# A change to a kernel

A Trainium2 kernel in raw Bass. Each change is traced through the code before it is run; then its result is given, and at the end why.

## The inputs

From the reference program:

~~~python
D_MODEL = 1024
BATCH = 1
SEQ = 512
DEPTH = 1
GRID_W = 64
CTX_LEN = 256
MIX_WIDTH = D_MODEL
RWKV_WIDTH = MIX_WIDTH // 2
HEAD_SIZE = 64
RWKV_HEADS = RWKV_WIDTH // HEAD_SIZE
FNET_WIDTH = MIX_WIDTH - RWKV_WIDTH
FNET_GROUPS = 8
FNET_GROUP_W = FNET_WIDTH // FNET_GROUPS
DECAY_LORA = 64
ICLR_LORA = 64
GATE_LORA = 128
N_DIR = 2
SHIFT_WIDTH = 3 * RWKV_WIDTH + N_DIR * (DECAY_LORA + ICLR_LORA + GATE_LORA)
IN_WIDTH = SHIFT_WIDTH + FNET_WIDTH
N_EXPERTS = 32
TOP_K = 4
D_FF = D_MODEL
SWIGLU_LIMIT = 7.0
SWIGLU_ALPHA = 1.702
EXPERT_BLOCK = 128
DEEPNORM_ALPHA = (2.0 * DEPTH) ** 0.25
DEEPNORM_BETA = (8.0 * DEPTH) ** -0.25
LN_EPS = 1e-5
GN_EPS = 64e-5
DEPTH_2 = 2
HEAD_DIM = 64
Q_BLOCK = 128
ROPE_THETA = 10000.0
EPS = 1e-6
NSA_HEADS = 8
NSA_KV_GROUPS = 2
NSA_CMP_LEN = 32
NSA_CMP_STRIDE = 16
NSA_CMP_HIDDEN = 128
NSA_SEL_LEN = 64
NSA_SEL_TOPK = 16
NSA_WINDOW = 512
FORCE_SCORE = 1e9
NSA_WIDTH = NSA_HEADS * HEAD_DIM
NSA_KV_WIDTH = NSA_KV_GROUPS * HEAD_DIM
def setup_inputs(seed=0):
    out = dict(first_inputs(seed))
    for name, value in second_inputs(seed + 1).items():
        if name != "x":
            out[name + "_2"] = value
    return out
def setup_inputs(seed=0):
    import zlib
    import numpy as np
    out = dict(_drawn_inputs(seed))
    spreads = {}
    factors = {'c_ctx': 2.88,
     'b_ada': 3.591,
     'w2_decay': 8.0,
     'a0': 3.39,
     'a2_iclr': 3.948,
     'r_k': 7.457,
     'k_k': 5.135,
     'k_a': 5.708,
     'gn_g': 8.0,
     'gn_b': 8.0,
     'b_fno': 8.0,
     'b_router': 8.0,
     'b1': 8.0,
     'b2': 8.0,
     'norm_g_2': 3.075,
     'mem_norm_g_2': 8.0,
     'nsa_q_norm_2': 8.0,
     'nsa_k_norm_2': 8.0,
     'cmp_pe_k_2': 8.0,
     'cmp_pe_v_2': 4.24,
     'fox_q_norm_2': 8.0,
     'fox_k_norm_2': 8.0,
     'mem_q_norm_2': 8.0,
     'mem_k_norm_2': 8.0}
    for name, (base, spread) in spreads.items():
        noise = np.random.default_rng([zlib.crc32(name.encode()), seed]).standard_normal(out[name].shape)
        drawn = base * np.exp(spread * noise) if base else spread * noise
        out[name] = __import__('jax').numpy.asarray(drawn.astype(out[name].dtype))
    for name, factor in factors.items():
        out[name] = (out[name] * factor).astype(out[name].dtype)
    return out
~~~

## The kernel

This version passes the check below. Parts that the changes do not touch are left out, as marked.

~~~python
from contextlib import ExitStack, contextmanager
import numpy as np
import concourse.bass as bass
from concourse import mybir
F32 = mybir.dt.float32
F32R = mybir.dt.float32r
I32 = mybir.dt.int32
U32 = mybir.dt.uint32
ALU = mybir.AluOpType
ACT = mybir.ActivationFunctionType
AX_X = mybir.AxisListType.X
P = 128
# ... lines 13 to 41 left out
              ((896, 1024), (1152, 1280), (1280, 1304), (3352, 3360)), ((2840, 3352),))
ROW_PLACE = ((0, 0), (0, 512), (0, 1024), (0, 1536), (0, 2048), (1, 0), (1, 288))
SILU_PIECES = ((1304, 1816), (3360, 3872), (4384, 4896))
NCMP = 31
RING = 20
LATE_SLOTS = 4
EARLY = 9
RING_AT = 229344 - RING * 8192
MAXB = 64
def constants():
    p = np.arange(P)[:, None]
    f = np.arange(P)[None, :]
    same = (p // CH) == (f // CH)
    small = {
        "ident": p == f,
        "upto": p <= f,
        "before": p < f,
        "ones": np.ones((P, P)),
        "iota": np.broadcast_to(f, (P, P)),
        "causal": np.where(f <= p, 0.0, NEG),
        "edges": np.broadcast_to(64.0 * np.arange(1, 9)[None, :], (P, 8)),
        "token": P * np.arange(TT)[None, :] + p - SEQ,
        "lane": 2 * (SEQ + p % 64) + p // 64,
        "headrow": (p % 32) == np.arange(8)[None, :],
        "halves": (p // 64) == (f // 64),
        "eye32": (p % E) == np.arange(E)[None, :],
        "tie": np.broadcast_to(np.arange(E)[None, :] / 64.0, (P, E)),
        "turn": np.broadcast_to((23 * np.arange(E) % E)[None, :], (P, E)),
    }
    lane, step = p % CH, np.arange(CH)[None, :]
    mixing = {
        "headones": same,
        "dirs": np.concatenate([lane < step, lane <= step, lane > step, lane >= step], 1),
        "restart": np.broadcast_to(np.arange(ALLT) % CH != 0, (P, ALLT)),
        "eye2": lane == step,
        "row0": np.broadcast_to(p % 32 == 0, (P, P)),
    }
    for b in (1, 2, 4, 8, 16, 32):
        pair = (lane // (2 * b)) == (step // (2 * b))
        low = pair & ((lane // b) % 2 == 1) & ((step // b) % 2 == 0)
        up = pair & ((lane // b) % 2 == 0) & ((step // b) % 2 == 1)
        mixing[f"near{b}"] = np.concatenate([low, up], 1)
        mixing[f"turned{b}"] = np.concatenate([up, low], 1)
    t = np.arange(SEQ)
    n = np.arange(32)
    ok = (n[None, :] < NCMP) & (n[None, :] * 16 + 31 <= t[:, None])
    def rows(a):
        return a.reshape(TT, P, -1).transpose(1, 0, 2).reshape(P, -1)
    small["cmpok"] = rows(ok)
    small["cmpadd"] = rows(np.where(ok, 0.0, NEG))
    half = 32
    ang = t[:, None].astype(np.float32) * (np.float32(10000.0) ** (-np.arange(half, dtype=np.float32) / half))
    small["cos"] = rows(np.cos(ang))
    small["sin"] = rows(np.sin(ang))
    k = 2 * np.pi * ((t[:, None] * t[None, :]) % SEQ) / SEQ
    j = np.arange(CH)
    q = 2 * np.pi * ((j[:, None] * j[None, :]) % CH) / CH
    norm = 1.0 / np.sqrt(SEQ * CH)
    big = {
        "dftc": rows(np.cos(k)),
        "dfts": rows(np.sin(k)),
        "chc": np.kron(np.eye(2), np.cos(q) * norm),
        "chs": np.kron(np.eye(2), -np.sin(q) * norm),
    }
    common = sum(a.shape[1] for a in small.values())
    small.update(mixing)
    def pack(tables):
        at, where, parts = 0, {}, []
        for name, a in tables.items():
            a = np.asarray(a, np.float32)
            where[name] = (at, a.shape[1])
            at += a.shape[1]
            parts.append(a)
        return np.ascontiguousarray(np.concatenate(parts, 1)), where
    return pack(small), pack(big), common
(SMALL, SMALL_AT), (BIG, BIG_AT), COMMON = constants()
class Chain:
    def __init__(self, eng, sem):
        self.eng, self.sem, self.n = eng, sem, 0
    def __call__(self, ins):
# ... lines 122 to 136 stand in the diff
    shape[axis] = n
    return ap.to_broadcast(shape)
def turn(nc, bank, ident, groups):
    with stage(nc, "turned", "evac_v", "evac_a") as (block, turned, evac_v, evac_a):
        @block.tensor
        def _(pe):
            for g, (srcs, _) in enumerate(groups):
                if g >= 4:
                    pe.wait_ge(evac_v if g % 2 == 0 else evac_a, (g - 4) // 2 + 1)
                at = 0
                for s in srcs:
                    n, m = s.shape[0], s.shape[1]
                    last = pe.transpose(bank[g % 4][0:m, at:at + n], s, ident[0:n, 0:n])
                    at += n
                last.then_inc(turned, 1)
        def copies(eng, g):
            dst = groups[g][1]
            return dst, bank[g % 4][0:dst.shape[0], 0:dst.size() // dst.shape[0]]
        @block.vector
        def _(dve):
            for g in range(0, len(groups), 2):
                dve.wait_ge(turned, g + 1)
                dst, src = copies(dve, g)
                dve.tensor_copy(dst, src if dst.ndim == 2 else src.rearrange("p (a b) -> p a b", a=dst.shape[1])).then_inc(evac_v, 1)
        @block.scalar
        def _(act):
            for g in range(1, len(groups), 2):
                act.wait_ge(turned, g + 1)
                dst, src = copies(act, g)
                act.activation(dst, src if dst.ndim == 2 else src.rearrange("p (a b) -> p a b", a=dst.shape[1]), ACT.Copy).then_inc(evac_a, 1)
def front(nc, A, ps, T, Q, ring, first_weights, H, spill):
    S = T["s"]
    nq = 4
    ada_names = [f"ada_in{i}" for i in range(len(ring))]
    with stage(nc, *ada_names, "lat_in", "ctx_in", "tab_in", "col_in", "ln_in", "c_in", "w_first", "sig_ready", "wide_ready", "prod", "part_out",
               "cols", "mapped", "sel_ready", "var_ready", "root_ready", "scaled", "turned", "turned_out", "normed", "spilled", "hi_done", "lo_done",
               "dve_step", "pool_step") as sems:
        block, ada_in = sems[0], sems[1:1 + len(ring)]
        (lat_in, ctx_in, tab_in, col_in, ln_in, c_in, w_first, sig_ready, wide_ready, prod, part_out, cols, mapped, sel_ready, var_ready,
         root_ready, scaled, turned, turned_out, normed, spilled, hi_done, lo_done, dve_step, pool_step) = sems[1 + len(ring):]
        w = A["w_ada"][0].rearrange("(k p) n -> p k n", p=P)
        x = T["xn"]
        mv = Q["stats"][:, 0:2 * TA].rearrange("p (t s) -> p t s", s=2)
        six = Q["stats"][:, 16:16 + 12 * TA].rearrange("p (t h s) -> p t h s", h=2, s=6)
        T_BANKS = (5, 6, 7)
        groups = [(t, h) for t in range(TA) for h in range(2)]
        jobs = [(0, k) for k in range(KD)] + [(1, k) for k in range(KD)]
        def rows_at(v, k):
            return Q["latT"][:, k, :] if v == 0 else Q["ctxT"][:, k, :]
        def result(v, k, which):
            return H[("lat_", "ctx_")[v] + which][:, k, :]
        @block.sync
        def _(sp):
            sp.dma_start(x[:, 0:TT, :], A["x"][0].rearrange("(t p) d -> p t d", p=P)).then_inc(lat_in, 16)
            sp.dma_start(x[:, TT:TA, :], A["ctx"][0].rearrange("(t p) d -> p t d", p=P)).then_inc(ctx_in, 16)
            for n in range(nq):
                if n >= len(ring):
                    sp.wait_ge(prod, n - len(ring) + 1)
                sp.dma_start(ring[n % len(ring)][:, :, :], w[:, :, n * 512:(n + 1) * 512]).then_inc(ada_in[n % len(ring)], 16)
            first_w = A["w_in"][0].rearrange("(k p) n -> p k n", p=P)
            for i, to in enumerate(first_weights):
                sp.dma_start(to, first_w[:, :, i * 256:(i + 1) * 256]).then_inc(w_first, 16)
            sp.wait_ge(normed, TT)
            sp.dma_start(spill[:, 0:4096].rearrange("p (t d) -> p t d", t=TT), x[:, 0:TT, :]).then_inc(spilled, 16)
            sp.wait_ge(w_first, 16 * len(first_weights))
            sp.wait_ge(spilled, 16)
        @block.scalar
        def _(act):
            act.dma_start(Q["c2"][:, 0:KD], A["c"][0].rearrange("(k p) -> p k", p=P)).then_inc(c_in, 16)
            act.dma_start(Q["c2"][:, KD:2 * KD], A["c_ctx"].rearrange("(k p) -> p k", p=P)).then_inc(c_in, 16)
            act.dma_start(T["small"][:, :], A["small"][:, 0:COMMON]).then_inc(tab_in, 16)
            act.dma_start(Q["col"][:, 0:16], A["b_ada"][0, 0:2 * D].rearrange("(k p) -> p k", p=P)).then_inc(col_in, 16)
            act.dma_start(Q["col"][:, 16:24], A["ln0_b"].rearrange("(k p) -> p k", p=P)).then_inc(col_in, 16)
            act.dma_start(Q["col"][:, 24:32], A["ln0_g"].rearrange("(k p) -> p k", p=P)).then_inc(col_in, 16)
            act.dma_start(Q["gain"][:, :], A["ln0_g"].partition_broadcast(P)).then_inc(ln_in, 16)
            act.dma_start(Q["bias"][:, :], A["ln0_b"].partition_broadcast(P)).then_inc(ln_in, 16)
            act.wait_ge(c_in, 32)
            act.activation(Q["csig"][:, :], Q["c2"][:, :], ACT.Sigmoid).then_inc(sig_ready, 1)
            for v, ts in enumerate((slice(0, TT), slice(TT, TA))):
                act.wait_ge(var_ready, v + 1)
# ... lines 217 to 297 left out
        def _(pe):
            def strips(n):
                pe.wait_ge(ada_in[n % len(ring)], 16 * (n // len(ring) + 1))
# ... lines 301 to 348 left out
def project_in(nc, A, bank, T, H, ring, whi, wlo, F):
# ... lines 350 to 352 left out
    with stage(nc, *names, "mu_in", "mu_ready", "lat", "ctx", "padded", "kept", "dve_step", "padded_used", "shift_done", "squashed", "w_hi", "w_lo",
               "wf_zeroed", "tab_in", "par_in", "mix_in") as sems:
        block, w_in = sems[0], sems[1:1 + nb]
        mu_in, mu_ready, lat, ctx, padded, kept, dve_step, padded_used, shift_done, squashed, w_hi, w_lo, wf_zeroed, tab_in, par_in, mix_in = sems[1 + nb:]
# ... lines 357 to 468 left out
def load_head(sp, A, rows, weights, l, c, memt, landed):
    sp.dma_start(rows[:, :, :], memt[l]).then_inc(landed, 16)
# ... lines 471 to 473 left out
def head_rows(pe, ps, bank, rows, weights, m):
    for k in range(KD):
        mm = pe.matmul(ps[:, bank, m * 256:(m + 1) * 256], rows[:, k, m * P:(m + 1) * P], weights[:, k, :, :].rearrange("p s d -> p (s d)"),
# ... lines 477 to 481 left out
def rwkv_prepare(nc, A, ps, T, W, c, memt, kvrows, kv1_in):
    S = T["s"]
# ... lines 484 to 487 left out
    with stage(nc, "low", "sig", "sq_in", "sumsq", "capped", "root", "inverse", "spread", "exp_in", "exps", "rk_ready", "rk_sum",
# ... lines 489 to 500 left out
        def _(sp):
            if c == 0:
                load_head(sp, A, W["memT1"], W["wkv1"], 1, 0, memt, kv1_in)
# ... lines 504 to 507 left out
        def _(pe):
# ... lines 509 to 534 left out
            pe.wait_ge(kv1_in, 48 * (c + 1))
# ... lines 536 to 636 left out
    S = T["s"]
# ... lines 638 to 903 left out
def load_modulation(sp, A, W, c, ada_in):
    w = A["w_ada"][0].rearrange("(k p) n -> p k n", p=P)
    for q in range(2):
        at = (4 + 2 * c + q) * 512
        for half in range(2):
            sp.dma_start(W["ada"][2 * q + half], w[:, 4 * half:4 * half + 4, at:at + 512]).then_inc(ada_in, 16)
    at = (4 + 2 * c) * 512
    sp.dma_start(W["adab"][:, :], A["b_ada"][:, at:at + 1024]).then_inc(ada_in, 16)
def rwkv_scan(nc, A, ps, T, W, c, memt, kv0_in, ada_in):
# ... lines 913 to 916 left out
    with stage(nc, "zeroed", "moved0", "moved1", "state0", "state1", "seen", "added", "based") as (
# ... lines 918 to 920 left out
        def _(sp):
            load_head(sp, A, W["memT0"], W["wkv0"], 0, c, memt, kv0_in)
            load_modulation(sp, A, W, c, ada_in)
        @block.gpsimd
        def _(pool):
# ... lines 926 to 931 left out
            rows = W["base"][:, :].rearrange("p (g s) -> p g s", s=P)
            pool.tensor_tensor(rows, rows, bc(T["gnb"][:, c * P:(c + 1) * P], 1, 8), ALU.add).then_inc(based, 1)
# ... lines 934 to 969 left out
def rwkv_output(nc, A, ps, T, W, c, memt, kvrows, kv0_in, kv1_in, ada_in, mods, mods_kept):
    S = T["s"]
    with stage(nc, "gates", "var_in", "root", "rw", "turned", "dve_step", "act_step", "kv_prod", "kv_out", "kv_kept", "ada_prod", "part_out", "ada_sum",
# ... lines 973 to 977 left out
        def _(sp):
            if c < 3:
                load_head(sp, A, W["memT1"], W["wkv1"], 1, c + 1, memt, kv1_in)
# ... lines 981 to 983 left out
            sp.dma_start(mods[:, c * 1024:(c + 1) * 1024], W["modrow"][:, :]).then_inc(mods_kept, 16)
            sp.wait_ge(kv_kept, 32)
        @block.tensor
        def _(pe):
# ... lines 988 to 992 left out
            pe.wait_ge(kv0_in, 48 * (c + 1))
            head_rows(pe, ps, 4, W["memT0"], W["wkv0"], 0)
            head_rows(pe, ps, 4, W["memT0"], W["wkv0"], 1).then_inc(kv_prod, 1)
            pe.wait_ge(ada_in, 80 * (c + 1))
# ... lines 997 to 1010 left out
        def _(act):
# ... lines 1012 to 1019 left out
            if c:
                act.wait_ge(mods_kept, 16 * c)
# ... lines 1022 to 1129 left out
def mix_out(nc, A, ps, T, spill, H, K, N, kvrows, mods, mods_kept):
    S = T["s"]
    with stage(nc, "w_in0", "w_in1", "w_in2", "w_in3", "x_in", "gate_in", "mod_in", "row_hi", "row_lo", "hi_done", "lo_done", "prod", "dve_step", "pool_step",
               "kv_in", "kv_mean", "kv_root") as sems:
        block, w_in, (x_in, gate_in, mod_in, row_hi, row_lo, hi_done, lo_done, prod, dve_step, pool_step, kv_in, kv_mean, kv_root) = sems[0], sems[1:5], sems[5:]
# ... lines 1135 to 1138 left out
        def _(sp):
# ... lines 1140 to 1145 left out
            sp.wait_ge(mods_kept, 64)
# ... lines 1147 to 1216 left out
def settle(nc, A, ps, T, R, M, N, sums, rows_in, raw_in, stored, kmt):
    S = T["s"]
# ... lines 1219 to 1222 left out
    with stage(nc, "b_in", "var_ready", "root_ready", "scaled", "normed", "taken", "h_ready", "kept", "saved", "turned", "ht_out", "high", "pool_step",
               "in_", "logit", "logit_out", "top", "e4", "sel", "gated", "rank", "gt_turned", "gt_out", "listed", "list_prod", "dve_step",
               "kt", "kt_out", "kt_saved", "zeroed", "spare") as (
            block, b_in, var_ready, root_ready, scaled, normed, taken, h_ready, kept, saved, turned, ht_out, high, pool_step,
            in_, logit, logit_out, top, e4, sel, gated, rank, gt_turned, gt_out, listed, list_prod, dve_step,
            kt, kt_out, kt_saved, zeroed, spare):
        @block.sync
        def _(sp):
# ... lines 1231 to 1235 left out
            for g in range(EARLY):
                sp.dma_start(M["raw"][:, (g + LATE_SLOTS) % RING, :, :], piece_source(A, g // 12, g % 12)).then_inc(raw_in[g], 16)
# ... lines 1238 to 1306 left out
        def _(act):
# ... lines 1308 to 1315 left out
            for t in range(TT):
# ... lines 1317 to 1319 left out
                act.dma_start(rows_in[t * P:(t + 1) * P, :], h[:, t, :]).then_inc(stored, 16)
# ... lines 1321 to 1330 left out
            act.wait_ge(top, 1)
# ... lines 1332 to 1338 left out
        def _(dve):
# ... lines 1340 to 1356 left out
            dve.tensor_tensor(T["g4"][:, :, :], R["m8"][:, :, 0:TOPK], bc(R["m8"][:, :, 0], 2, TOPK), ALU.subtract).then_inc(top, 1)
# ... lines 1358 to 1388 left out
            done(dve.tensor_tensor(place, bc(S("turn"), 2, E), bc(key, 1, E), ALU.is_equal))
# ... lines 1390 to 1404 left out
            dve.wait_ge(stored, 16 * TT)
# ... lines 1406 to 1426 left out
def experts(nc, A, ps, T, R, M, raw_in, stored, gathered, rows_in, sums, mods, last_in):
    S = T["s"]
    NP, NS, EU = 12, RING, RING // int(np.gcd(RING, 12))
# ... lines 1430 to 1433 left out
    with stage(nc, "used", "indexed", "picked", "bias_done", "turned", "x_out", "biased", "mixed", "sig", "acted", "at", "at_out",
# ... lines 1435 to 1437 left out
        def counter(eng, name, first=0):
            r = eng.alloc_register(name)
            eng.reg_mov(r, first)
            return r, lambda top=MAXB - 1: eng.snap(r, min_val=first, max_val=top)
# ... lines 1442 to 1446 left out
        def _(sp):
            r, now = counter(sp, "sp_blocks")
            def reload(e, j, count):
                sp.reg_add(r, r, blocks_of(sp, e))
                w = now(MAXB)
                for s in range(count):
# ... lines 1453 to 1456 left out
                    sp.dma_start(M["raw"][:, (slot + LATE_SLOTS) % RING, :, :], piece_source(A, source, ahead % NP)).then_inc(raw_in[slot], 16)
            sp.wait_ge(gathered, 16)
            for g in range(EARLY, NS):
                if g == NP:
                    source = expert_at(sp, 1)
                sp.dma_start(M["raw"][:, (g + LATE_SLOTS) % RING, :, :], piece_source(A, 0 if g < NP else source, g % NP)).then_inc(raw_in[g], 16)
# ... lines 1463 to 1471 left out
        def _(pool):
            r, now = counter(pool, "pool_blocks")
            def gather(w):
                pool.wait_ge(stored, 16 * TT)
                pool.wait_ge(indexed, w + 1)
                pool.indirect_dma_start(M["xrow"][:, :], None, rows_in.rearrange("t (h d) -> (t h) d", h=2), bass.IndirectOffsetOnAxis(ap=M["index"][:, :], axis=0)).then_inc(gathered, 16)
# ... lines 1478 to 1518 left out
            scatter(w, last_in)
        @block.tensor
        def _(pe):
# ... lines 1522 to 1526 left out
            def turn_rows(w):
                pe.wait_ge(gathered, w * 16 + 16)
                for k in range(KD // 2):
                    for half, rows in enumerate((slice(0, HT), slice(HT, P))):
                        o, x, eye = ps[:, TURNED + half, k * HT:(k + 1) * HT], M["xrow"][rows, k * P:(k + 1) * P], S("ident")[rows, rows]
# ... lines 1532 to 1538 left out
            def expert(i, j):
                e = i * EU + j
                with pe.Fori(0, blocks_of(pe, e)) as _:
                    w = now()
                    def piece(s):
                        slot, turn_no = (NP * j + s) % NS, (NP * j + s) // NS
                        pe.wait_ge(raw_in[slot], i * (16 * EU * NP // NS) + (16 * turn_no + 16))
                        for k in range(2):
                            kk = 2 * (s % 4) + k
                            for h in range(2):
# ... lines 1549 to 1553 left out
                                mm = pe.matmul(o, x, M["raw"][:, (slot + LATE_SLOTS) % RING, k, h * 512:(h + 1) * 512], start=(s >= 8 and kk == 0), stop=(kk == 7))
# ... lines 1555 to 1654 left out
def combine(nc, A, ps, T, x, G, rows, sums, mods, last_in):
    with stage(nc, "par_in", "b2_in", "biased", "var_ready", "root_ready", "dve_step") as (
            block, par_in, b2_in, biased, var_ready, root_ready, dve_step):
        @block.sync
        def _(sp):
# ... lines 1660 to 1664 left out
            sp.wait_ge(last_in, 16)
            for t in range(TT):
                sp.dma_start(x[:, t, :], sums[t * P:(t + 1) * P, :]).then_inc(rows[t], 16)
# ... lines 1668 to 1683 left out
        def _(dve):
# ... lines 1685 to 1687 left out
            def add_rows(t):
                dve.wait_ge(rows[t], 16)
# ... lines 1690 to 1708 left out
def project_z(nc, A, l, ps, T, L, x, X, ss, Z, silu, sg, sq, r, hi_t, lo_t, raw, hi, lo):
    S = T["s"]
# ... lines 1711 to 1726 left out
    with stage(nc, *[f"raw_in{i}" for i in range(nr)], "hi_done", "lo_done", "used", "prod", "prod_out", "sig", "silu_out", "mean_in", "root", "dve_step",
               "gain_in", "rest_in", "sums", "row_mean", "row_root", "h_ready", "h_turned", "row_hi", "row_lo") as sems:
        block, raw_in, rest = sems[0], sems[1:1 + nr], sems[1 + nr:]
# ... lines 1730 to 1734 left out
        def _(sp):
            sp.dma_start(X["ng"][:, :], A["norm_g_2"][l].partition_broadcast(P)).then_inc(gain_in, 16)
            for q in range(count):
# ... lines 1738 to 1744 left out
                for a, b in pieces[n]:
                    sp.dma_start(raw[q % nr][:, :, to:to + b - a], w[:, step * part:step * part + step, a:b]).then_inc(raw_in[q % nr], 16)
# ... lines 1747 to 1791 left out
        def _(act):
            def high(q):
                act.wait_ge(raw_in[q % nr], landed[q])
# ... lines 1795 to 1920 left out
def compressed(nc, ps, T, L, Z, r, loads):
    S = T["s"]
# ... lines 1923 to 1925 left out
    with stage(nc, "pe_t", "pe_out", "blk", "hid", "sg", "silu", "hid_t", "hid_out", "two", "two_out", "k_mean", "k_root", "k_normed", "kc_t", "kc_out",
# ... lines 1927 to 1936 left out
        def _(pe):
# ... lines 1938 to 1940 left out
            for l in range(32):
                pe.wait_ge(blk, 2 + 2 * (l // 16))
                for i in range(2):
                    for g, rows in enumerate(groups):
                        at = 32 * (2 * i + g)
                        last = pe.matmul(ps[at:at + 32, 1, 0:P], Z["blk"][rows, i, l, :], L["cw1"](i, l)[rows, :], start=(l == 0), stop=(l == 31))
# ... lines 1947 to 2029 left out
def attention(nc, ps, T, Z, units, outs, loads=()):
    S = T["s"]
    NB = 3
    with stage(nc, "scores", "top", "expd", "normed", "pt", "pt_out", "pv", "o_out", "dve_step", "loaded") as (
            block, scores, top, expd, normed, pt, pt_out, pv, o_out, dve_step, loaded):
# ... lines 2035 to 2091 left out
        def _(act):
            def exponentials(i):
                u = units[i]
                act.wait_ge(top, i + 1)
# ... lines 2096 to 2112 left out
        def _(dve):
            done = Chain(dve, dve_step)
            def maximum(i):
# ... lines 2116 to 2118 left out
                dve.tensor_scalar(Z["nm"][:, i % 4, :], Z["mx"][:, i % 4, :], -1.0, None, ALU.mult).then_inc(top, 1)
# ... lines 2120 to 2140 left out
def turn_and_forget(nc, ps, bank, T, Z, L, groups):
    S = T["s"]
    F_BANK = 4
    with stage(nc, "turned", "evac_v", "evac_a", "eased", "sq", "logf", "cum", "blank", "cum_out", "low_out", "dve_step") as (
# ... lines 2145 to 2147 left out
        rows = ((0, 0), (64, 0), (0, 1), (64, 1))
# ... lines 2149 to 2171 left out
        def _(act):
# ... lines 2173 to 2188 left out
            for at, sign in rows:
# ... lines 2190 to 2194 left out
        def _(dve):
# ... lines 2196 to 2215 left out
            for at, sign in rows:
# ... lines 2217 to 2225 left out
def finish(nc, A, ps, T, U, l, x, oT, raw, hi, lo):
# ... lines 2227 to 2235 left out
    with stage(nc, *[f"raw_in{i}" for i in range(nr)], "hi_done", "lo_done", "used", "gates", "branch", "sg", "mul", "o_hi", "o_lo", "summed",
               "u_turned", "u_hi", "u_lo", "out_used", "out_prod", "out_added", "dve_step") as sems:
        block, raw_in, rest = sems[0], sems[1:1 + nr], sems[1 + nr:]
        (hi_done, lo_done, used, gates, branch, sg, mul, o_hi, o_lo, summed, u_turned, u_hi, u_lo, out_used, out_prod, out_added, dve_step) = rest
        @block.sync
        def _(sp):
            for q in range(ahead, every):
# ... lines 2243 to 2247 left out
                if q >= count:
                    n, part = (q - count) // 2, (q - count) % 2
                    src = A["w_out_2"][l].rearrange("(k p) n -> p k n", p=P)[:, 4 * part:4 * part + 4, n * 512:(n + 1) * 512]
                    sp.dma_start(to, src).then_inc(raw_in[q % nr], 16)
# ... lines 2252 to 2255 left out
                elif b == 0:
                    for g in range(2):
                        half = A[names[0]][l].rearrange("(g r d) n -> g d r n", g=2, r=4)[g][:, :, n * 512:(n + 1) * 512]
                        sp.dma_start(to[g * HS:(g + 1) * HS, :, :], half).then_inc(raw_in[q % nr], 16)
# ... lines 2260 to 2262 left out
                sp.dma_start(to, src).then_inc(raw_in[q % nr], 16)
# ... lines 2264 to 2331 left out
        def _(act):
            def high(q):
                if q >= ahead:
                    act.wait_ge(raw_in[q % nr], landed[q])
# ... lines 2336 to 2440 left out
def program(nc, A, out):
# ... lines 2442 to 2448 left out
    with ExitStack() as top:
        def sb(ctx, name, shape, dt=F32):
            return ctx.enter_context(nc.sbuf_tensor(name, shape, dt))
        top.enter_context(nc.allow_non_contiguous_dma(reason="vectors of a few thousand elements, channel by partition"))
        psum = top.enter_context(nc.psum_tensor("ps", [P, 8, 512], F32))
# ... lines 2454 to 2456 left out
        T["small"] = sb(top, "small", [P, COMMON])
# ... lines 2458 to 2461 left out
        last_in = top.enter_context(nc.semaphore("last_rows_added"))
        gathered = top.enter_context(nc.semaphore("rows_gathered"))
        kv0_in = top.enter_context(nc.semaphore("kv0_landed"))
        kv1_in = top.enter_context(nc.semaphore("kv1_landed"))
        ada_in = top.enter_context(nc.semaphore("late_ada_landed"))
        mods_kept = top.enter_context(nc.semaphore("late_modulation_kept"))
        rows = [top.enter_context(nc.semaphore(f"rows_back{i}")) for i in range(TT)]
        T["onerow"] = sb(top, "onerow", [1, P])
        T["memrs"] = sb(top, "memrs", [P, 2])
        ident = T["s"]("ident")
        N = {"stats": sb(top, "stats1", [P, 96]), "minus": sb(top, "minus1", [P, TT])}
# ... lines 2473 to 2476 left out
        with ExitStack() as mix:
# ... lines 2478 to 2481 left out
            with ExitStack() as mt:
# ... lines 2483 to 2491 left out
                with ExitStack() as ft:
                    fT_at = nc.sbuf_base
                    T["fT"] = sb(ft, "fT", [P, FN // P, SEQ])
                    T["xn"] = sb(ft, "xn", [P, TA, D])
                    spare = T["xn"][:, :, :].rearrange("p t d -> p (t d)")
                    nbig = BIG.shape[1]
                    B = {"tab": spare[:, 0:nbig], "bf": spare[:, nbig:nbig + 4],
                         "wf": spare[:, nbig + 4:nbig + 4 + 4 * P].rearrange("p (j e) -> p j e", e=P)}
                    T["b"] = lambda n: B["tab"][:, BIG_AT[n][0]:BIG_AT[n][0] + BIG_AT[n][1]]
                    with ExitStack() as one:
                        early_at = nc.sbuf_base
                        early_w = sb(one, "early_w", [P, 3, KD, 256])
                        ring_in = [early_w[:, i, :, :] for i in range(3)]
                        H = {"ctx_lo": sb(one, "h_ctx_lo", [P, KD, CTX], F32R)[:, :, :],
                             "lat_hi": sb(one, "h_lat_hi", [P, KD, SEQ], F32R)[:, :, :], "ctx_hi": sb(one, "h_ctx_hi", [P, KD, CTX], F32R)[:, :, :],
                             "lat_lo": nc.alloc_sbuf_tensor_at("h_lat_lo", [P, KD, SEQ], F32R, offset=mix_at)[:, :, :]}
                        with ExitStack() as s:
                            Q = {n: sb(s, "fr_" + n, shape) for n, shape in {
                                "latT": [P, KD, SEQ], "part": [P, 2, 512], "stats": [P, 96], "c2": [P, 2 * KD], "csig": [P, 2 * KD], "col": [P, 32],
                                "map": [P, 2 * KD, 2], "gb": [P, KD, 2], "sel": [P, 2]}.items()}
                            for n, shape, at in (("ctxT", [P, KD, CTX], fT_at), ("gain", [P, D], w2_at), ("bias", [P, D], w2_at + 4096),
                                                 ("h", [P, 2, 512], gng_at)):
                                Q[n] = nc.alloc_sbuf_tensor_at("fr_" + n, shape, F32, offset=at)
                            mt_flat = T["mT"][:, :, :].rearrange("p a b -> p (a b)")
                            ring = [mt_flat[:, i * 4096:(i + 1) * 4096].rearrange("p (k n) -> p k n", k=KD) for i in range(3)]
                            front(nc, A, ps, T, Q, ring, ring_in, H, spill)
                        with ExitStack() as s:
                            whi = [sb(s, f"w_hi{i}", [P, KD, P], F32R)[:, :, :] for i in range(2)]
                            wlo = [nc.alloc_sbuf_tensor_at(f"w_lo{i}", [P, KD, 256], F32R, offset=early_at + 8192 * i)[:, :, :] for i in range(3)]
                            T["mu"] = sb(s, "mu", [P, 4, SHIFT // P])
                            T["padg"] = [sb(s, f"padg{i}", [P, GRID_H + 2, GRID_W + 2]) for i in range(2)]
                            T["padc"] = [sb(s, f"padc{i}", [P, CTX + 2]) for i in range(2)]
                            T["nbr"] = sb(s, "nbr", [P, 2 * SEQ + CTX])
                            project_in(nc, A, bank, T, H, ring_in, whi, wlo, B)
                    with ExitStack() as s:
                        B["f12"] = sb(s, "f12", [P, 2, TT, FN])
                        B["spec"] = sb(s, "spec", [P, 4, SEQ])
                        Y = {n: sb(s, "four_" + n, shape) for n, shape in {"mem": [P, 2, D], "sq": [P, 2, D], "memT": [P, LAYERS, KD, CTX],
                                                                           "mg": [P, LAYERS, KD]}.items()}
                        fourier(nc, A, ps, T, B, Y, memt)
                with ExitStack() as s:
                    W, start_of = {}, {}
                    for n, shape in {
                        "ar": [P, 2, TA, 2, P], "bt": [P, 2, ALLT], "kt": [P, 2, ALLT],
                        "vrow": [P, TA, P], "arow": [P, 2, TA, P], "brow": [P, 2, TA, P], "krow": [P, 2, TA, P],
                        "qt": [P, 2, TT, P], "gt": [P, 2, NCH, HS], "hp": [P, 2, NCH, HS], "yr": [P, TT, 2, P],
                        "pc": [P, 2, NCH], "tot": [P, 2, NCH], "bon": [P, 16]}.items():
                        start_of[n] = nc.sbuf_base
                        W[n] = sb(s, "cur_" + n, shape)
                    for l, at in ((0, start_of["arow"]), (1, start_of["qt"])):
                        W[f"memT{l}"] = nc.alloc_sbuf_tensor_at(f"kv_memT{l}", [P, KD, CTX], F32, offset=at)
                        W[f"wkv{l}"] = nc.alloc_sbuf_tensor_at(f"kv_w{l}", [P, KD, 2, P], F32, offset=at + 8192)
                    W["modrow"] = sb(s, "cur_modrow", [1, 1024])
                    keys = nc.alloc_sbuf_tensor_at("late_ada", [P, 3, 4, 512], F32, offset=start_of["ar"])
                    W["kvout1"] = nc.alloc_sbuf_tensor_at("kv_out1", [P, 2, 2 * P], F32, offset=start_of["yr"])
                    for c in range(4):
                        with ExitStack() as q:
                            for n, shape in {"lw": [P, 2, ALLT], "a": [P, 2, ALLT], "ci": [P, 2, ALLT],
                                             "e1": [P, 2, ALLT], "kd": [P, 2, ALLT], "kk": [P, ALLT], "t0": [P, ALLT], "inv": [P, 2 * TA],
                                             "rk": [P, 2, SEQ]}.items():
                                W[n] = sb(q, f"prep{c}_" + n, shape)
                            rwkv_prepare(nc, A, ps, T, W, c, memt, kvrows, kv1_in)
                        with ExitStack() as q:
                            for n, shape in {"m": [P, 3, 8, 256], "xy": [P, 3, 2, 512], "xt": [P, 3, 512]}.items():
                                W[n] = sb(q, f"unit{c}_" + n, shape)
                            rwkv_chunks(nc, ps, T, W)
                        with ExitStack() as q:
                            for n, shape in {"states": [P, 2, NCH, HS], "base": [P, 1024], "mean": [P, 16], "var": [P, 16], "big": [P, 1024],
                                             "rw": [P, TT, P], "kvout0": [P, 2, 2 * P], "ada3": [P, 4, 512],
                                             "part": [P, 2, 512], "adab": [1, 1024]}.items():
                                W[n] = sb(q, f"out{c}_" + n, shape)
                            W["ada"] = [keys[:, i, :, :] for i in range(3)] + [W["ada3"][:, :, :]]
                            rwkv_scan(nc, A, ps, T, W, c, memt, kv0_in, ada_in)
                            rwkv_output(nc, A, ps, T, W, c, memt, kvrows, kv0_in, kv1_in, ada_in, mods, mods_kept)
            with ExitStack() as s:
                H = {n: sb(s, "mix_" + n, [P, KD, SEQ], F32R) for n in ("hi", "lo")}
                raw_at = nc.sbuf_base
                K = {"raw": [sb(s, f"o_raw{i}", [P, 4, 512]) for i in range(4)],
                     "lo": [nc.alloc_sbuf_tensor_at(f"o_lo{i}", [P, 4, 512], F32R, offset=raw_at + 8192 * i) for i in range(4)],
                     "hi": [sb(s, f"o_hi{i}", [P, 4, 512], F32R) for i in range(4)]}
                for n, shape in {"g1": [P, D], "both": [P, D], "gated": [P, 2, 512], "mkg": [P, LAYERS, P], "kr": [P, 16]}.items():
# ... lines 2573 to 2585 stand in the diff
                M = {"raw": nc.alloc_sbuf_tensor_at("raw", [P, RING, 2, D], F32, offset=RING_AT), "b12": sb(moe, "ex_b12", [P, D], F32R),
                     "none": sb(moe, "ex_none", [P, 1], U32), "yrow": yrow, "to": to}
                with ExitStack() as s:
                    N["hrow"] = x
                    N["b1r"] = sb(s, "b1r", [P, D])
                    N["kmT"] = sb(s, "st_kmT", [P, LAYERS * 1024])
                    for n, shape in {"wr": [P, KD, E], "br": [1, E], "lg": [P, TT, E], "m8": [P, TT, 8], "i4f": [P, TT, TOPK], "sum4": [P, TT],
                                     "sel": [P, TT, E], "gates": [P, TT, E], "eq": [P, TT * TOPK, E], "part": [P, TT * TOPK, E],
                                     "first": [P, E], "key": [P, E], "place": [P, E, E], "pairs": [P, E, E], "rank": [P, TT * TOPK], "blk": [P, TT * TOPK], "low": [P, TT * TOPK], "over": [P, E, 8], "nblk": [P, E],
                                     "who": [P, TT * TOPK, 64]}.items():
                        R[n] = sb(s, "rt_" + n, shape)
                    R["i8"] = sb(s, "rt_i8", [P, TT, 8], U32)
                    settle(nc, A, ps, T, R, M, N, sums, rows_in, raw_in, stored, kmt)
                with ExitStack() as s:
                    for n, shape in {"arow": [P, 2, 256], "gl": [P, 2, 2, 256], "xrow": [P, 512], "xT": [P, KD, 64], "aT": [P, KD, 64]}.items():
                        M[n] = sb(s, "ex_" + n, shape)
                    M["pick"] = sb(s, "ex_pick", [P, P], F32R)
                    M["index"] = sb(s, "ex_index", [P, 1], U32)
                    M["gcol"] = sb(s, "ex_gcol", [P, 1])
# ... lines 2605 to 2613 stand in the diff
                combine(nc, A, ps, T, x, G, rows, sums, mods, last_in)
        T["mask"] = sb(top, "mask", [P, 2, P], F32R)
        T["headrow"] = sb(top, "headrow", [P, 8], F32R)
        with stage(nc, "copied") as (block, copied):
            @block.vector
            def _(dve):
                dve.tensor_copy(T["mask"][:, 0, :], ident).then_inc(copied, 1)
# ... lines 2621 to 2632 stand in the diff
    with ExitStack() as lay:
        L = {n: sb(lay, "ly_" + n, shape) for n, shape in {
            "qg": [P, HS], "kg": [P, 3, HS], "fqg": [P, HS], "fkg": [P, HS], "mqg": [P, P], "fb": [P, 8]}.items()}
        hh, hl = sb(lay, "hh", [P, KD, SEQ], F32R), sb(lay, "hl", [P, KD, SEQ], F32R)
        oT = sb(lay, "oT", [P, 12, SEQ])
        ss = sb(lay, "ss", [P, 4])
        r = sb(lay, "headr", [P, 100])
        with ExitStack() as zs:
            zb = sb(zs, "zb", [P, TT, 800])
            silu = sb(zs, "silu", [P, 12, SEQ])
            Z = {"zb": zb, "gate": sb(zs, "gate", [P, TT, 24])}
            early_at = nc.sbuf_base + 5120 * 4
            za = Z["za"] = sb(zs, "za", [P, TT, 2560])
            spare = za[:, :, :].rearrange("p t n -> p (t n)")
            with ExitStack() as s:
                X = {n: sb(s, "in_" + n, shape) for n, shape in {"h": [P, TT, D], "ng": [P, D], "tmp": [P, D]}.items()}
                zring = split_ring(s, sb, "z", oT, 2, 3)
                del zring[0][5:]
                sq = silu[:, 8:12, :].rearrange("p a b -> p (a b)")
                project_z(nc, A, l, ps, T, L, x, X, ss, Z, silu, oT[:, 10:12, :], sq, r, hh, hl, *zring)
            for n in ("qT", "fqT", "fkT", "mqT"):
                Z[n] = sb(zs, n, [P, 4, SEQ])
            for i, n in enumerate(("kcT", "vcT", "ksT", "kwT")):
                Z[n] = oT[:, 8 + i, :]
            groups = []
            for n, a in (("fqT", 1024), ("fkT", 1536), ("mqT", 2048), ("qT", 0)):
                groups += tiles4(Z[n], lambda t, c, a=a: za[:, t, a + c * P:a + (c + 1) * P], 4, TT)
            for n, a in (("vcT", 512), ("kcT", 640), ("ksT", 768), ("kwT", 896)):
                groups.append(([za[:, t, a:a + P] for t in range(TT)], Z[n][:, :]))
            Z["p"] = spare[:, 0:3072].rearrange("p (i x n) -> p i x n", i=3, x=2)
            Z["pT"] = spare[:, 3072:5120].rearrange("p (i x n) -> p i x n", i=2, x=2)
            cw1b = spare[:, 5120:9216].rearrange("p (l h) -> p l h", h=P)
            L["cw2"] = sb(zs, "cw2", [P, 2, HS])
            L["pe"] = sb(zs, "pe", [32, 2, 2, HS])
            late = sb(zs, "late", [P, 2048])
            kmT = late[:, 0:1024].rearrange("p (h t) -> p h t", h=4)
            vm = late[:, 1024:2048].rearrange("p (m n) -> p m n", m=2)
            halves = [oT[:, 0:4, :].rearrange("p a b -> p (a b)").rearrange("p (l h) -> p l h", h=P), late[:, :].rearrange("p (l h) -> p l h", h=P)]
            L["cw1"] = lambda i, l: cw1b[:, l, :] if i else halves[l // 16][:, l % 16, :]
            loads = []
            for i, name in enumerate("kv"):
                for g in range(2):
                    w1 = A[f"cmp_w1_{name}_2"][l].rearrange("(l d) h -> d l h", d=HS)
                    for part in range(2):
                        to = cw1b[:, 16 * part:16 * part + 16, :] if i else halves[part][:, :, :]
                        loads.append((to[g * HS:(g + 1) * HS, :, :], w1[:, 16 * part:16 * part + 16, :]))
                    loads.append((L["pe"][:, i, g, :], A[f"cmp_pe_{name}_2"][l]))
                loads.append((L["cw2"][:, i, :], A[f"cmp_w2_{name}_2"][l]))
            def common(s, tag):
                for n, shape in {"nm": [P, 4, 2], "mx": [P, 4, 2], "sum": [P, 4, 2],
                                 "rs": [P, 4, 2]}.items():
                    Z[n] = sb(s, f"{tag}_{n}", shape)
            def masked(i):
                return T["mask"][:, 0, :], T["mask"][:, 1, :], i * P, (i + 1) * P
            def result(j, chunk, first=()):
                return {"first": first, "from": ps[:, 6 + j % 2, :], "to": oT[:, chunk, :], "silu": silu[:, chunk, :]}
            with ExitStack() as fox:
                Z["lf"] = sb(fox, "lf", [P, 2, TT, 8])
                Z["cc"] = sb(fox, "cc", [P, 2, SEQ], F32R)
                turn_and_forget(nc, ps, bank, T, Z, L, groups)
                common(fox, "fox")
                units, outs = [], []
                for c in range(4):
                    outs.append(result(c, 4 + c))
                    for i in range(TT):
                        n = (i + 1) * P
                        unit = {"n": n, "gate": None, "out": c, "joint": None, "lanes": []}
                        for side in range(2):
                            at, h = slice(HS * side, HS * side + HS), 2 * c + side
                            pick = T["headrow"][at, h:h + 1]
                            unit["lanes"].append({
                                "q": Z["fqT"][at, c, i * P:n], "k": Z["fkT"][at, c, 0:n],
                                "extra": [(Z["cc"][at, 0, i * P:n], pick.to_broadcast([HS, n]), 0, n),
                                          (pick.to_broadcast([HS, P]), Z["cc"][at, 1, 0:n], 0, n), masked(i)],
                                "v": [zb[:, kb, 288 + h * HS:288 + (h + 1) * HS] for kb in range(i + 1)],
                                "o": ps[at, 6 + c % 2, i * P:n], "start": True, "stop": True})
                        units.append(unit)
                attention(nc, ps, T, Z, units, outs, loads)
            with ExitStack() as nsa:
                Z["cpT"] = sb(nsa, "cpT", [P, 2, SEQ])
                Z["vc"] = sb(nsa, "vc", [P, P])
                with ExitStack() as s:
# ... lines 2715 to 2744 left out
        with ExitStack() as s:
# ... lines 2746 to 2777 left out
~~~

## The check

Each version is built for the chip and then run in the instruction-level simulator with its race detector on. The run must end, and the outputs must be finite and agree with the reference within bounds. A version can fail by a data race, a semaphore race, a deadlock, NaN or inf, wrong values, a read of memory that it has not written, or a refusal by the build. The simulator fills memory that was never written with NaN and refuses most reads of bytes that still belong to an earlier tile.

## Change 1, to the kernel above

~~~diff
--- before.py
+++ after.py
@@ -122,15 +122,23 @@
         ins.then_inc(self.sem, 1)
         self.n += 1
         self.eng.wait_ge(self.sem, self.n)
+LEFT = {"keep": ExitStack(), "sems": [], "turn": 0}
 @contextmanager
 def stage(nc, *names):
-    with ExitStack() as keep:
-        sems = [keep.enter_context(nc.semaphore(n)) for n in names]
-        with nc.Block() as block:
-            yield (block, *sems)
-        for s in sems:
-            nc.sync.sem_clear(s)
-        nc.all_engine_barrier()
+    keep = ExitStack()
+    sems = [keep.enter_context(nc.semaphore(f"{n}_{LEFT['turn']}")) for n in names]
+    for s in LEFT["sems"]:
+        nc.gpsimd.sem_clear(s)
+    with nc.Block(no_gpsimd_drain=True) as block:
+        yield (block, *sems)
+    LEFT["keep"].close()
+    LEFT["keep"], LEFT["sems"], LEFT["turn"] = keep, sems, 1 - LEFT["turn"]
+def settle_stages(nc):
+    for s in LEFT["sems"]:
+        nc.gpsimd.sem_clear(s)
+    nc.all_engine_barrier()
+    LEFT["keep"].close()
+    LEFT["keep"], LEFT["sems"] = ExitStack(), []
 def bc(ap, axis, n):
     ap = ap.unsqueeze(axis)
     shape = list(ap.shape)
@@ -2573,13 +2581,13 @@
                     N[n] = sb(s, "mo_" + n, shape)
                 mix_out(nc, A, ps, T, spill, H, K, N, kvrows, mods, mods_kept)
         x = sb(top, "x", [P, TT, D])
+        raw_in = [top.enter_context(nc.semaphore(f"raw_in{i}")) for i in range(RING)]
+        stored = top.enter_context(nc.semaphore("rows_stored"))
         with ExitStack() as route:
             T["g4"] = sb(route, "g4", [P, TT, TOPK])
             T["gT"] = sb(route, "gT", [P, P])
             yrow, to = sb(route, "ex_yrow", [P, 512]), sb(route, "ex_to", [P, 1], U32)
             with ExitStack() as moe:
-                raw_in = [moe.enter_context(nc.semaphore(f"raw_in{i}")) for i in range(RING)]
-                stored = moe.enter_context(nc.semaphore("rows_stored"))
                 R = {"nblki": sb(moe, "nblki", [P, E], I32), "order": sb(moe, "order", [P, E], I32), "list": sb(moe, "list", [P, MAXB + 3], U32), "shares": sb(moe, "shares", [P, MAXB + 2])}
                 for i, n in enumerate(("slot", "share", "where")):
                     R[n] = x[:, i, :].rearrange("p (j s) -> p j s", s=64)
@@ -2605,9 +2613,6 @@
                     M["ready"] = sb(s, "ex_ready", [P, 1], U32)
                     M["gate"] = sb(s, "ex_gate", [P, 512])
                     experts(nc, A, ps, T, R, M, raw_in, stored, gathered, rows_in, sums, mods, last_in)
-                for sem in raw_in + [stored]:
-                    nc.sync.sem_clear(sem)
-                nc.all_engine_barrier()
             with ExitStack() as s:
                 G = {n: sb(s, "c_" + n, shape) for n, shape in {"extra": [P, TT, D], "gate": [P, D], "gain": [P, D], "bias": [P, D], "b2": [P, D],
                                                                 "stats": [P, 96]}.items()}
@@ -2621,12 +2626,14 @@
                 dve.tensor_copy(T["mask"][:, 1, :], T["s"]("causal")).then_inc(copied, 1)
                 dve.tensor_copy(T["headrow"][:, :], T["s"]("headrow")).then_inc(copied, 1)
                 dve.wait_ge(copied, 3)
+        settle_stages(nc)
         with nc.Fori(0, LAYERS) as l:
             layer(nc, A, ps, bank, T, x, l, sb, kvrows, kmt)
+            settle_stages(nc)
         load_stage(nc, [(out[0].rearrange("(t p) d -> p t d", p=P), x[:, :, :])])
-        for sem in [gathered, last_in, kv0_in, kv1_in, ada_in, mods_kept] + rows:
+        for sem in [gathered, last_in, kv0_in, kv1_in, ada_in, mods_kept, stored] + raw_in + rows:
             nc.gpsimd.sem_clear(sem)
-        nc.all_engine_barrier()
+        settle_stages(nc)
 def layer(nc, A, ps, bank, T, x, l, sb, kvrows, kmt):
     S = T["s"]
     ident = S("ident")
~~~

### Trace

1. Hunks in order.
 - Hunk 1 rewrites `stage`. Semaphore names gain a suffix 0 or 1, and the set lives on in `LEFT` after its block. The previous stage's set is cleared by `nc.gpsimd` ahead of the new block. The block takes `no_gpsimd_drain=True`. The sync clear and the `nc.all_engine_barrier()` after each block go. `settle_stages` is new.
 - Hunk 2 moves the 20 `raw_in` and `stored` from `moe` to `top`.
 - Hunk 3 removes their clear and barrier after `experts`.
 - Hunk 4 adds `settle_stages` before the layer loop, at the end of its body, and at the program end, and puts `stored` and `raw_in` on the final clear list.
 No buffer, PSUM bank or tensor shape changes.

2. Do two consecutive stages share a semaphore? Call the first stages S0, S1 and S2, with `turn` 0 at S0.
 - S0 allocates names ending `_0`, and `LEFT["sems"]` is empty, so nothing is cleared. Its block runs, the empty stack closes, LEFT becomes S0's set and turn becomes 1.
 - S1 allocates its set while S0's is still held, so the physical semaphores differ. gpsimd clears S0's set, S1's block runs, and only then does `LEFT["keep"].close()` free S0's set.
 - S2 may reuse S0's numbers but not S1's, which are still held.
 The set being cleared is never the one being used in the adjacent block.

3. Can an increment in S2 arrive before gpsimd's clear of the same number, issued before S1's block? gpsimd executes those clears before its own part of S1's block and before it reaches that block's end. The other engines enter S2 only after the end of S1's block. This needs the block's end to be a meeting of all engines. The earlier code had sync clear every semaphore directly after the block, with no barrier in between. Waits on scalar, vector and tensor would have been clearable mid-wait if the block's end did not gather them. The printed design therefore rests on a gathering end in both versions, and the option name removes only gpsimd's drain. S0's clear is thus ordered ahead of S2's increments.

4. Can gpsimd clear S0's set while another engine still waits on it? The clear follows S0's block end on gpsimd's queue, and the other engines pass their waits before they arrive there. Sync also ends blocks with completion waits, such as `sp.wait_ge(w_first, 16 * len(first_weights))`, `sp.wait_ge(spilled, 16)` and `sp.wait_ge(kv_kept, 32)`. Those increments have landed before the clear.

5. What does the lost drain expose? The Trainium skill says a sequencer instruction does not wait for earlier engine instructions to complete. A Pool instruction whose increment nobody awaits in its block could therefore increment after the next stage's `sem_clear`, and its memory write could outlive the block.
 - In `rwkv_scan`, `pool.tensor_tensor(rows, rows, ...).then_inc(based, 1)` updates `W["base"]` and increments `based`. The waiter is not among the printed lines of that stage. The increment has a dedicated semaphore, which only has a purpose if something waits on it, but that line is left out.
 - `pool_step` in `front`, `mix_out` and `settle` is a name for the `Chain` class, whose `self.eng.wait_ge(self.sem, self.n)` makes the engine wait on each of its own increments. The bodies are left out, and none of the printed ones shows an unawaited Pool increment.
 - `turn` and the `copied` stage have no gpsimd body.
 This remains the exposed spot, with no printed line that fails.

6. The last Pool operation of `experts` is `scatter(w, last_in)`, an indirect DMA. Its semaphore is not a stage semaphore, and `combine` has `sp.wait_ge(last_in, 16)` before it loads `sums`. Does its source survive? The scatter's row and offsets are `yrow` and `to`, allocated from `route`, which stays open through `combine`. The tensors of `G` take the space freed by `moe`, above them. The late scatter therefore neither loses its operands nor meets a cleared semaphore.

7. The gather in `experts` increments `gathered`, and `pe.wait_ge(gathered, w * 16 + 16)` consumes each one. The reading of `M["index"]` is complete by then. `stored` reaches 64 from four scalar DMAs and is awaited as `16 * TT` by vector in `settle` and by Pool in `gather`.

8. Are the moved semaphores reused before their late clear? `raw_in` now stays at its final counts through `combine` and both layer trips. `project_z` and `finish` create their own stage semaphores, named like `raw_in0_0`, beside the held `raw_in0`; those are separate handles and names. `settle` and `experts` are called once, outside the `Fori`, so no wait meets old counts. Because the hold is at `top`, the numbers cannot be handed to a later stage uncleared. The clear in hunk 4 covers all 20 plus `stored` for the next launch.

9. Loop trips. Before `nc.Fori`, `settle_stages` clears the `copied` set, crosses a barrier and empties LEFT.
 - The first stage in the body is traced with LEFT empty, so no clear for an outside set is baked into the loop.
 - Inside, each set is cleared by its successor. The last set is cleared at the body's end, and the barrier follows. A second trip therefore starts with every set at 0, ordered for all engines, and the last trip leaves the same state.
 - `turn` is only a Python suffix, so an odd number of stages in the body does no harm.
 - The stage made by `load_stage` is settled at the end, and the final clears precede that `all_engine_barrier`.

10. Does the count of live semaphores pass 256?
 - The top holds `last_in`, `gathered`, `kv0_in`, `kv1_in`, `ada_in`, `mods_kept`, four `rows`, 20 `raw_in` and `stored`, which is 31.
 - `settle` prints about 32 names, and `experts` prints only part of its list. Even 50 for it gives about 113.
 - `front` has 3 + 26, and `project_in` has its ring plus 16, before the 21 are allocated.
 - `project_z` has 22 plus its ring, and `finish` 17 plus its ring.
 All pairs stay far below 256, even with some reserved.

11. Suffix collisions: within one stage, `w_in0` becomes `w_in0_0`, distinct from `w_in1_0`. Neighbouring stages both using `dve_step` get `dve_step_0` and `dve_step_1`, which is why the suffix exists. Top names such as `rows_back0` cannot equal a suffixed stage name.

12. Does SBUF reuse lose an order by the missing second barrier? For sync, tensor, scalar and vector, the block's end still stands between old users and new ones. For these four engines the removed barrier only ordered sync's clear. For Pool, order comes from semaphores other engines awaited before that end, as in steps 6 and 7.

13. Weighing: the double set is consistent, the loop is closed by a barrier, and the moved semaphores are neither reused nor left uncleared. The riskiest new access is gpsimd clearing the previous set without its drain. For the printed late Pool operation it is closed by `sp.wait_ge(last_in, 16)` and the life of `yrow` and `to`. If something fails, an unawaited Pool increment would give a semaphore race first. The forecast is a pass.

Verdict before the run: it passes the check (chance of passing: 77 in 100).

### Result

The version failed with a data race.

~~~text
RaceCondition: Single-core race (core 0)
WRITE(c_gate) without proper synchronization with prior op WRITE(ex_ready) which is Pool instruction #410, but this WRITE is only synchronized with Pool instructions through #409. The current op is SDMA packets on HWDGE queue of SP (qSPDynamicHW) engines 0,1,2,3,4,5,6,7,8,9,10,11,12,13,14,15 (#517 on engine 0).
Prior Instruction I-12257 :  PL TensorTensor wait:S[y_out_1]>=R[Pool_tmp_12253] out=[dt.uint32@ex_ready_set:[[1, 128], [1, 1]]] in=[dt.uint32@ex_none_set:[[1, 128], [1, 1]], dt.uint32@ex_none_set:[[1, 128], [1, 1]]] op=AluOpType.add 
Current Instruction I-13396 :  SP DMACopy out=[dt.float32@c_gate_set:[[1024, 128], [1, 1024]]] in=[dt.float32@late_modulation_set+3072:[[0, 128], [1, 1024]]] queue=qSPDynamicHW mode=Copy oob_is_err=True cce_op=AluOpType.bypass single_packet=False ant_dge_precooked=True  update:S[par_in_0]+=16
~~~

## Trying a fix

The prior WRITE is Pool instruction #410, a TensorTensor into `ex_ready` that waits on `y_out_1`; the current one is `combine`'s SP DMA into `c_gate`, updating `par_in_0` and covering Pool only through #409. `M["ready"]` is closed with the inner stack of `experts`; `G["gate"]` then takes freed bytes. The message shows no increment on #410. `no_gpsimd_drain=True` lets Pool reach the block's end with #410 in flight, and hunk 3 removed the later barrier. Step 6 followed only `yrow`, `to` and `last_in`, and step 12 assumed awaited increments. A repair must complete Pool's last writes before the meeting of engines. `stage` is the place: the writing line is left out, `last_in` belongs to a DMA, and every stage reusing SBUF has the same exposure.

~~~diff
--- before.py
+++ after.py
@@ -130,5 +130,5 @@
     for s in LEFT["sems"]:
         nc.gpsimd.sem_clear(s)
-    with nc.Block(no_gpsimd_drain=True) as block:
+    with nc.Block() as block:
         yield (block, *sems)
     LEFT["keep"].close()
~~~

With the default block end, Pool drains before the engines meet, so #410 finishes before SP can issue the load of `c_gate`, and the same holds for every other stage. The alternating semaphore sets, Pool clears, removed barriers and moved `raw_in` stay. No semaphore or byte is added. The remaining risk is a fault hidden behind this one, in `combine` or the layer loop, where a clear might lack an order; the trace's account of those clears holds, so a pass is likely. Chance of passing: 88 in 100.

The patched version passed the check.

The run confirms that Pool's drain at the block's end orders `ex_ready` before `c_gate` and that no second fault follows in the check; the patched version was not run on a chip. The patch cures the fault, but gives up the dropped drain in all stages. "every stage reusing SBUF has the same exposure" is too wide: a stage whose Pool reads and writes are all awaited, or one without Pool work such as `turn`, leaves no Pool access of its own in flight at its block's end. "A repair must complete Pool's last writes before the meeting of engines" is too strict: an increment on the write to `ex_ready`, awaited by SP before it issues the load of `c_gate`, would order this pair too, without a drain in every stage.

## Why change 1 failed

The deciding rule is from the Trainium skill's PSUM page: sequencer instructions wait for earlier ones to be dispatched, not completed, while a drain waits until the engine is idle. In the original kernel the default block end drained Pool, and a clear and a barrier followed.

On a chip the order is equally missing. A late Pool write would overwrite one word per partition of the gate. Whether it can land after a DMA that starts behind the block's end is not run and is unclear, since a DMA's first byte takes about 0.6 µs.

The trace in hindsight. Step 6 went wrong. It noted that "The tensors of `G` take the space freed by `moe`", yet tested only `yrow` and `to`, the operands of the scatter. It never asked which Pool writes go to tensors of the closing `s`, where `M["ready"] = sb(s, "ex_ready", [P, 1], U32)` stands in the diff's own context. Step 12 then claimed "For Pool, order comes from semaphores other engines awaited before that end", which no line supports for every Pool write.

Step 5 had the right mechanism, a write that "could outlive the block", but set it aside because no printed line failed. Step 13 let `sp.wait_ge(last_in, 16)` stand for all of Pool's last work, though `last_in` belongs to the scatter's DMA and not to the write to `ex_ready`. Step 13 also forecast the wrong kind of failure, a semaphore race from an unawaited increment; the run reports a data race on memory, by a Pool write that is printed with no increment at all. A late Pool increment would be covered by the drain in the patched version.

Two counts in step 10 are off: `front` has 25 names after its ring, not 26, and `project_z` has 19, not 22. The conclusion there is unaffected.

To carry over. When a change drops an engine's drain at the end of a block, list every tensor that any engine, that one included, or a DMA may touch after that block, or whose storage is freed and reused, scratch tensors included. Check that each of that engine's last reads and writes of it is ordered by its completion ahead of the next conflicting access, either by a wait of the next user, or by a wait that some engine passes or an explicit drain of that engine before the block's end.
